# A change to a kernel

A Trainium2 kernel in raw Bass. Each change is traced through the code before it is run; then its result is given, and at the end why.

## The inputs

From the reference program:

~~~python
D_MODEL = 1024
BATCH = 1
SEQ = 256
DEPTH = 2
MEM_LEN = 256
MLA_HEADS = 8
MLA_NOPE = 64
MLA_ROPE = 32
MLA_V = 64
Q_LORA = 384
KV_LORA = 256
ROPE_THETA = 10000.0
Q_BLOCK = 128
HG_HEADS = 4
HG_KDIM = 128
HG_VDIM = 128
HG_CHUNK = 64
MEM_HEADS = 4
MEM_HDIM = 128
D_FF = 2816
N_BRANCH = 3
NORM_EPS = 1e-6
MLA_QK = MLA_NOPE + MLA_ROPE
HG_K = HG_HEADS * HG_KDIM
HG_V = HG_HEADS * HG_VDIM
MEM_W = MEM_HEADS * MEM_HDIM
IN_SPLITS = (Q_LORA, KV_LORA, MLA_ROPE, HG_K, HG_K, HG_V, HG_V, MEM_W, N_BRANCH * D_MODEL)
D_IN = sum(IN_SPLITS)
CHUNK = 64
MIX_WIDTH = D_MODEL
RWKV_HEADS = 8
RWKV_HEAD_DIM = 64
RWKV_WIDTH = RWKV_HEADS * RWKV_HEAD_DIM
DECAY_LORA = 64
ICL_LORA = 64
GATE_LORA = 128
RWKV_IN = 3 * RWKV_WIDTH + DECAY_LORA + ICL_LORA + GATE_LORA
RET_HEADS = 4
RET_QK_DIM = 64
RET_V_DIM = 128
RET_QK_WIDTH = RET_HEADS * RET_QK_DIM
RET_V_WIDTH = RET_HEADS * RET_V_DIM
RET_IN = 2 * RET_QK_WIDTH + 2 * RET_V_WIDTH
PROJ_WIDTH = RWKV_IN + RET_IN
LN_X_EPS = 64e-5
def setup_inputs(seed=0):
    out = dict(first_inputs(seed))
    for name, value in second_inputs(seed + 1).items():
        if name != "x":
            out[name + "_2"] = value
    return out
def setup_inputs(seed=0):
    import zlib
    import numpy as np
    out = dict(_drawn_inputs(seed))
    spreads = {}
    factors = {'q_lat_norm': 8.0,
     'kv_lat_norm': 6.675,
     'hg_out_norm': 3.937,
     'mem_norm': 8.0,
     'ffn2_norm': 2.922,
     'k_k_2': 3.215,
     'ln_x_b_2': 8.0}
    for name, (base, spread) in spreads.items():
        noise = np.random.default_rng([zlib.crc32(name.encode()), seed]).standard_normal(out[name].shape)
        drawn = base * np.exp(spread * noise) if base else spread * noise
        out[name] = __import__('jax').numpy.asarray(drawn.astype(out[name].dtype))
    for name, factor in factors.items():
        out[name] = (out[name] * factor).astype(out[name].dtype)
    return out
~~~

## The kernel

This version passes the check below. Parts that the changes do not touch are left out, as marked.

~~~python
from contextlib import ExitStack
import concourse.bass as bass
import numpy as np
from concourse import mybir
F32 = mybir.dt.float32
F32R = mybir.dt.float32r
BF16 = mybir.dt.bfloat16
I32 = mybir.dt.int32
U8 = mybir.dt.uint8
ALU = mybir.AluOpType
ACT = mybir.ActivationFunctionType
AX = mybir.AxisListType.X
P = 128
T = 256
TT = T // P
D = 1024
DC = D // P
DEPTH = 2
FF = 2816
FP = FF // T
EPS = 1e-6
# ... lines 22 to 28 left out
RW_H, RW_N, RW_W = 8, 64, 512
CHUNK = 64
RET_H, RET_K, RET_V = 4, 64, 128
# ... lines 32 to 44 left out
    def done(self, ins, name, key=0):
# ... lines 46 to 48 left out
    def after(self, eng, name, key=0):
# ... lines 50 to 57 left out
def constants():
    parts, at, n = [], {}, 0
    def add(name, a):
        nonlocal n
        a = np.asarray(a, np.float32).reshape(P, -1)
        parts.append(a)
        at[name] = (n, a.shape[1])
        n += a.shape[1]
    i = np.arange(P)
    col, row = i[None, :], i[:, None]
# ... lines 68 to 73 stand in the diff
        rot[64 + 16 + m, 64 + m] = -1.0
        rot[64 + m, 64 + 16 + m] = 1.0
    add("rot_mla", rot)
    rot = np.zeros((P, P))
# ... lines 78 to 82 left out
    add("inv_freq", (10000.0 ** (-np.arange(0, ROPE, 2, dtype=np.float32) / ROPE)).astype(np.float32)[i % 16])
    t = np.arange(T)[None, :]
# ... lines 85 to 90 left out
    for h in (1, 2, 4, 8, 16, 32):
        pair = (row // (2 * h) == col // (2 * h))
        add(f"low{h}", pair & (row % (2 * h) >= h) & (col % (2 * h) < h))
    add("up1", (row // 2 == col // 2) & (row < col))
    half = RET_K // 2
# ... lines 96 to 121 left out
    at, n = {}, 0
# ... lines 123 to 126 left out
COL1, COL2 = columns(VEC1), columns(VEC2)
def program(nc, ins, out, plan, counted, const_at):
# ... lines 129 to 132 left out
    with ExitStack() as ctx:
        def sb(name, shape, dt=F32):
            return ctx.enter_context(nc.sbuf_tensor(name, shape, dt))
        sig = Signals(nc, ctx, plan, counted)
        sem, done, after = sig.sem, sig.done, sig.after
# ... lines 138 to 144 left out
        rms = sb("rms", [P, T])
        rms_col = sb("rms_col", [P, TT])
        var = sb("var", [P, T])
        var_col = sb("var_col", [P, TT])
        cst = sb("cst", [P, ins["constants"].shape[1]])
        hg_mask = sb("hg_mask", [P, 8, P], U8)
        vec = sb("vec", [P, DEPTH * (N1 + N2)])
        cur = sb("cur", [P, N2])
        memn = sb("memn", [P, DC, T])
        rope_cos = sb("rope_cos", [P, T])
        rope_sin = sb("rope_sin", [P, T])
# ... lines 156 to 162 stand in the diff
        def at(name, slot, shape, dt=F32):
            return nc.alloc_sbuf_tensor_at(name, [shape[0], *shape[1:]], dt, offset=base + int(slot * 4096))
        def over_x(name, slot, shape, dt=F32):
            return nc.alloc_sbuf_tensor_at(name, [shape[0], *shape[1:]], dt, offset=xg_at + int(slot * 4096))
        ps = ctx.enter_context(nc.psum_tensor("ps", [P, 8, 512], F32))
        def C(name):
            o, n = const_at[name]
            return cst[:, o:o + n]
        ident = C("ident")
# ... lines 172 to 174 left out
        unit_used = sem("unit_used")
# ... lines 176 to 191 left out
        def ring_load(sp, q, slot, dst, src):
            sp.wait_ge(lo_ready, q * 3 + slot + 1)
            sp.dma_start(dst, src).then_inc(raw_full[slot], 16)
        def split_hi(act, q, slot):
            act.wait_ge(raw_full[slot], q * 16 + 16)
            act.wait_ge(unit_used, q * 3 + slot + 1)
            nc.scalar.copy(w_hi[:, slot, :], raw[:, slot, :]).then_inc(hi_ready, 1)
        def split_lo(dve, q, slot):
            dve.wait_ge(hi_ready, q * 3 + slot + 1)
            nc.vector.tensor_tensor(w_lo[:, slot, :], raw[:, slot, :], w_hi[:, slot, :].bitcast(F32),
                                    ALU.subtract).then_inc(lo_ready, 1)
        def unit_split(pe, q, slot):
            pe.wait_ge(lo_ready, q * 3 + slot + 4)
        def unit_done(eng, q, slot):
            eng.wait_ge(unit_used, q * 3 + slot + 4)
        def mm3(out_ap, wh, wl, ah, al, first, last, moving_w=False):
            for n, (w, a) in enumerate(((wh, ah), (wh, al), (wl, ah))):
                l, r = (a, w) if moving_w else (w, a)
                mm = nc.tensor.matmul(out_ap, l, r, start=first and n == 0, stop=last and n == 2,
                                      skip_group_check=True)
# ... lines 212 to 217 stand in the diff
        def norm_act(act, n, gain, q):
            for p in range(DC // 2):
# ... lines 220 to 229 left out
            nc.scalar.activation(var_col[:, :], var_col[:, :], ACT.Sqrt).then_inc(sqrt_ready, 1)
# ... lines 231 to 235 left out
        def norm_dve(dve, n, gain, q):
# ... lines 237 to 239 left out
            for c in range(DC) if gain else ():
                dve.wait_ge(xhi_ready, n * 8 + c + 1)
                nc.vector.scalar_tensor_tensor(out=x_lo[:, c, :], in0=x[:, c, :], scalar=gain(c),
                                               in1=x_hi[:, c, :].bitcast(F32), op0=ALU.mult,
                                               op1=ALU.subtract).then_inc(xg_ready, 1)
# ... lines 245 to 252 left out
            nc.vector.reciprocal(rms_col[:, :], var_col[:, :]).then_inc(rms_ready, 1)
# ... lines 254 to 269 left out
        def pair(bank):
            return ps[:, bank, :].rearrange("p (a t) -> p a t", a=2)
# ... lines 272 to 283 left out
        def ffn_act(act, q, f):
# ... lines 285 to 287 left out
            def high(i):
                act.wait_ge(h_done, f * FP + i + 1)
                nc.scalar.copy(h_hi[:, :, :], hid[:, :, :]).then_inc(hh_done, 1)
# ... lines 291 to 302 left out
        def ffn_dve(dve, q, f, n):
            def take_a(i, q_, slot):
                unit_done(dve, q_, slot)
                nc.vector.tensor_tensor(ta[:, :, :], pair(4), rms2, ALU.mult).then_inc(ta_done, 1)
            def take_b(i, q_, slot):
                unit_done(dve, q_, slot)
                nc.vector.tensor_tensor(tb[:, :, :], pair(5), rms2, ALU.mult).then_inc(tb_done, 1)
# ... lines 310 to 312 left out
            def low(i):
                dve.wait_ge(hh_done, f * FP + i + 1)
                nc.vector.tensor_tensor(h_lo[:, :, :], hid[:, :, :], h_hi[:, :, :].bitcast(F32),
                                        ALU.subtract).then_inc(hl_done, 1)
# ... lines 317 to 337 left out
        def ffn_pe(pe, q, f, n):
            def hidden(q_, slot, bank, first=False):
# ... lines 340 to 347 left out
                last.then_inc(unit_used, 1)
            def output(q_, slot, i, final=False):
                unit_split(pe, q_, slot)
                pe.wait_ge(hl_done, f * FP + i + 1)
                for d in range(DC):
                    for k in range(2):
                        last = mm3(ps[:, d // 2, (d % 2) * T:(d % 2 + 1) * T], *tile3(slot, k * D + d * P, P),
                                   h_hi[:, k, :], h_lo[:, k, :], False, final and k == 1 and d % 2 == 1)
                    if final and d in (1, 3, 5):
                        last.then_inc(ffn_out, 1)
                last.then_inc(unit_used, 1)
# ... lines 359 to 365 stand in the diff
                hidden(q + i - 1, 2, 4)
                pe.wait_ge(tb_done, f * FP + i)
                hidden(q + i, 0, 5)
                output(q + i, 1, i - 1)
            output(q + FP - 1, 2, FP - 1, True)
# ... lines 371 to 411 left out
        def prologue_act(act):
# ... lines 413 to 417 left out
            nc.scalar.activation(var[:, :], var[:, :], ACT.Sqrt).then_inc(mem_sqrt, 1)
# ... lines 419 to 425 left out
        def prologue_dve(dve):
# ... lines 427 to 434 left out
            for p in range(DC // 2):
                dve.wait_ge(turned_x, p + 1)
                nc.vector.tensor_copy(x[:, 2 * p:2 * p + 2, :], pair(p)).then_inc(x_new, 1)
# ... lines 438 to 440 left out
            for p in range(DC // 2):
                dve.wait_ge(turned_mem, p + 1)
                nc.vector.tensor_copy(memn[:, 2 * p:2 * p + 2, :], pair(p)).then_inc(memt_ready, 1)
            dve.wait_ge(mem_sum, 1)
            nc.vector.tensor_scalar(var[:, :], ps[:, 5, 0:T], 1.0 / D, EPS, ALU.mult, ALU.add).then_inc(mem_var, 1)
            TS, TTo = nc.vector.tensor_scalar, nc.vector.tensor_tensor
# ... lines 447 to 505 left out
        def V(ins_, key=None, then=False):
            own = vector_sig(ins_, key)
            if key is None or then:
                after(nc.vector, "vector_done", own)
        def A(ins_, key=None, then=False):
            own = scalar_sig(ins_, key)
            if key is None or then:
                after(nc.scalar, "scalar_done", own)
        def G(ins_, key=None, then=False):
            own = pool_sig(ins_, key)
            if key is None or then:
                after(nc.gpsimd, "pool_done", own)
        def need(eng, **keys):
            for name, key in keys.items():
                for k in (key if isinstance(key, list) else [key]):
                    after(eng, name + "_done", k)
        def uq_(q, j):
            return q + j // 3, j % 3
        def bank2(b):
            return ps[:, b:b + 2, :].rearrange("p b (a t) -> p (b a) t", a=2)
        def bank4(b):
            return ps[:, b:b + 4, :].rearrange("p b (a t) -> p (b a) t", a=2)
        U_C, U_HQ, U_HF, U_HI, U_MQ, U_UQ, U_UKV, U_MK, U_MV, U_HG = 0, 3, 5, 7, 9, 11, 13, 14, 16, 18
# ... lines 529 to 584 left out
        def mix1_sp(sp, l, n, q):
            w = ins["w_in"]
            def unit(j, src, k, cols):
                q_, s = uq_(q, j)
# ... lines 589 to 598 left out
            q_, s = uq_(q, U_UKV)
            sp.wait_ge(lo_ready, q_ * 3 + s + 1)
# ... lines 601 to 620 left out
        def mix1_pool(pool, l, n, q):
            norm_pool(pool, n)
            need(pool, vector="g_cum")
            for lev, h in enumerate(LEVELS + (128,)):
                if lev == 0:
                    need(pool, vector="hg_k")
                lo_, up_, mid = halves(g_cum, h)
                dl, du, _ = halves(hg_d, h)
# ... lines 629 to 632 left out
                    G(nc.gpsimd.tensor_tensor(du, up_, C("ones").unsqueeze(1).broadcast_to([P, HG_H, P]), ALU.mult),
                      ("d", lev))
# ... lines 635 to 639 left out
                kl, _, _ = halves(hg_k, h)
                _, qu, _ = halves(hg_q, h)
                ol, ou, _ = halves(hg_kq, h)
                G(nc.gpsimd.tensor_tensor(ol, dl, kl, ALU.mult))
                G(nc.gpsimd.tensor_tensor(ou, du, qu, ALU.mult), ("kq", lev))
        def mix1_act(act, l, n, q):
# ... lines 646 to 696 left out
            act.wait_ge(unit_used, q * 3 + U_UKV + 4)
# ... lines 698 to 778 left out
        def mix1_dve(dve, l, n, q):
# ... lines 780 to 785 left out
            TTo, TS, STT = nc.vector.tensor_tensor, nc.vector.tensor_scalar, nc.vector.scalar_tensor_tensor
# ... lines 787 to 965 left out
        def project(pe, q, j, cols, rhs_hi, rhs_lo, k, width, outs, first_wait=None):
            q_, s = uq_(q, j)
            unit_split(pe, q_, s)
            started = set()
            for i in range(k):
                if first_wait:
                    first_wait(i)
                for off, o, bank in outs:
                    last = mm3(o, *tile3(s, i * width + off, P), rhs_hi[:, i, :], rhs_lo[:, i, :],
                               i == 0 and bank not in started, i == k - 1)
                    started.add(bank)
            last.then_inc(unit_used, 1)
        def project_rows(pe, q, j, a_hi, a_lo, k, base_, width, outs, signal_unit=True):
            q_, s = uq_(q, j)
            unit_split(pe, q_, s)
            started = set()
            for i in range(k):
                wh, wl = tile3(s, base_ + i * width, width)
                for o, tt, bank in outs:
                    last = mm3(o, wh, wl, a_hi[:, i, tt * P:(tt + 1) * P], a_lo[:, i, tt * P:(tt + 1) * P],
                               i == 0 and bank not in started, i == k - 1, moving_w=True)
                    started.add(bank)
            if signal_unit:
# ... lines 989 to 995 stand in the diff
            def w_in(j, bank):
                project(pe, q, j, 256, x_hi, x_lo, DC, 256, cols2(bank))
            project(pe, q, 0, 256, x_hi, x_lo, DC, 256, cols2(0),
                    first_wait=lambda i: pe.wait_ge(xg_ready, n * 8 + i + 1))
            norm_pe(pe, n)
            w_in(1, 1)
            q_, s = uq_(q, 2)
            unit_split(pe, q_, s)
            for i in range(DC):
                wh, wl = tile3(s, i * 160, 160)
                mm3(ps[:, 2, 0:T], wh[:, 0:P], wl[:, 0:P], x_hi[:, i, :], x_lo[:, i, :], i == 0, False)
                last = mm3(ps[0:QK, 2, T:2 * T], wh[:, 64:160], wl[:, 64:160], x_hi[:, i, :], x_lo[:, i, :], False, i == DC - 1)
            last.then_inc(unit_used, 1)
# ... lines 1009 to 1028 left out
            for h in range(2):
                outs = [(m * QK, ps[:, 4 + 2 * h + m // 2, (m % 2) * T:(m % 2 + 1) * T][0:QK],
                         m // 2) for m in range(4)]
                q_, s = uq_(q, U_UQ + h)
# ... lines 1033 to 1037 left out
                last.then_inc(unit_used, 1)
# ... lines 1039 to 1047 left out
            q_, s = uq_(q, U_UKV)
# ... lines 1049 to 1060 left out
            last.then_inc(unit_used, 1)
# ... lines 1062 to 1153 left out
            for b in range(3):
# ... lines 1155 to 1165 left out
                hi_, lo_, key = ((oa_hi, oa_lo, "oa_lo"), (oh_hi, oh_lo, "oh_lo"), (om_hi, om_lo, "om_lo"))[b]
# ... lines 1167 to 1172 left out
            for h in range(4):
                need(pe, vector=("gate", 2, h))
                project(pe, q, U_OUT + h, 256, m_hi, m_lo, DC, 256, cols2(4 + h),
                        first_wait=(lambda i: need(pe, vector=("m_lo", i))) if h == 0 else None)
        U_R, U_K, U_V, U_LORA, U_RQK, U_RV, U_UP, U_RG, U_OUT2 = 0, 2, 4, 6, 7, 9, 11, 12, 14
        RWKV_IN = 3 * RW_W + 256
        LEVELS2 = (2, 4, 8, 16, 32)
        NCH = T // CHUNK
        pad = at("pad", 0, [P, 4, T + 1])
        shift_diff = at("shift_diff", 2, [P, 4, T])
        r_t = at("r_t", 3, [P, 4, T])
        kh_t = at("kh_t", 4, [P, 4, T])
        v_t = at("v_t", 5, [P, 4, T])
# ... lines 1186 to 1189 left out
        rate = at("rate", 9, [P, 4, T])
        g_t = at("g_t", 10, [P, 4, T])
        kk = at("kk", 11, [P, 4, T])
        kk_sq = at("kk_sq", 12, [P, 4, T])
        bonus = at("bonus", 13, [P, 4, T])
        glog = at("glog", 14, [P, 4, T])
        e_g = at("e_g", 15, [P, 4, T])
        e_ng = at("e_ng", 16, [P, 4, T])
        e_end = sb("e_end", [P, 4, NCH])
        rqk = at("rqk", 17, [P, 4, T])
        rqk_tmp = at("rqk_tmp", 18, [P, 4, T])
        ret_v = at("ret_v", 2, [P, TT, 512])
        ret_g = at("ret_g", 0, [P, 4, T])
# ... lines 1203 to 1211 stand in the diff
        n_low = [sc("n_low0", 0), sc("n_low1", 2)]
        z_up = [sc("z_up0", 5), sc("z_up1", 6)]
        z_low = [sc("z_low0", 7), sc("z_low1", 15)]
        s_rb = [sc("s_rb0", 17), sc("s_rb1", 18)]
        s_rk = [over_x("s_rk0", 0, [P, 8, P]), over_x("s_rk1", 1, [P, 8, P])]
        s_ak = [over_x("s_ak0", 2, [P, 8, P]), over_x("s_ak1", 3, [P, 8, P])]
# ... lines 1218 to 1220 left out
        w_t = at("w_t", 14, [P, 4, T])
        u_nat = at("u_nat", 0, [P, TT, 512])
# ... lines 1223 to 1232 stand in the diff
        def mix2_sp(sp, l, n, q):
            def w_in(j, c0):
                q_, s = uq_(q, j)
                ring_load(sp, q_, s, raw[:, s, :].rearrange("p (k n) -> p k n", k=DC),
# ... lines 1237 to 1241 left out
            q_, s = uq_(q, U_UP)
            sp.wait_ge(lo_ready, q_ * 3 + s + 1)
# ... lines 1244 to 1247 left out
            ring_load(sp, q_, s, raw[:, s, 512:1024], ins["g_lora_up_2"][bass.ds(l, 1), :, :].rearrange(
# ... lines 1249 to 1251 left out
            for h in range(4):
                q_, s = uq_(q, U_OUT2 + h)
                ring_load(sp, q_, s, raw[:, s, :].rearrange("p (k n) -> p k n", k=DC),
                          ins["w_out_2"][bass.ds(l, 1), :, h * 256:h * 256 + 256].rearrange(
                              "o (k p) n -> p (o k) n", p=P))
        def mask8(name):
# ... lines 1258 to 1263 stand in the diff
                    G(nc.gpsimd.tensor_tensor(n_off[tt][:, :, :], n_low[tt][:, :, :], mask8(f"low{h}"), ALU.mult),
                      ("n_off", i, tt))
        def mix2_act(act, l, n, q):
            norm_act(act, n, gain_of(1, 1), q)
            def split(j):
                split_hi(act, *uq_(q, j))
            for j in range(3, 9):
                split(j)
            need(act, vector="kk")
            A(nc.scalar.activation(kk_sq[:, :, :], kk[:, :, :], ACT.Square), "kk_sq")
# ... lines 1274 to 1282 left out
            for h in range(2):
                unit_done(act, *uq_(q, U_RV + h))
# ... lines 1285 to 1289 left out
            unit_done(act, *uq_(q, U_UP))
            for c in range(4):
                A(nc.scalar.activation(rate[:, c, :], ps[:, 6 + c // 2, (c % 2) * T:(c % 2 + 1) * T], ACT.Sigmoid,
# ... lines 1293 to 1299 stand in the diff
            A(nc.scalar.activation(glog[:, :, :], glog[:, :, :], ACT.Ln, bias=1.0), "ln")
            need(act, vector="log_sigmoid")
# ... lines 1302 to 1308 stand in the diff
            need(act, vector="ret_g")
            A(nc.scalar.activation(ret_g[:, :, :], ret_g[:, :, :], ACT.Silu), "ret_g")
            split(15)
            split(16)
# ... lines 1313 to 1321 stand in the diff
                A(nc.scalar.copy(akv[:, tt, :], ps[:, 4 + tt, :]), ("akv", tt))
            for i in range(len(LEVELS2)):
                for tt in range(TT):
                    need(act, tensor=("w1", i, tt))
                    A(nc.scalar.copy(s_ak[tt][:, :, :], heads8(2 * tt)), ("w1", i, tt))
            for tt in range(TT):
                need(act, tensor=("u0", tt))
# ... lines 1329 to 1343 stand in the diff
            return ps[:, b:b + 2, :].rearrange("p b (h t) -> p (b h) t", t=P)
        def mix2_dve(dve, l, n, q):
            norm_dve(dve, n, gain_of(1, 1), q)
            dve.wait_ge(rms_ready, n + 1)
            def split(j):
                split_lo(dve, *uq_(q, j))
            def used(j):
                unit_done(dve, *uq_(q, j))
            TTo, TS, STT = nc.vector.tensor_tensor, nc.vector.tensor_scalar, nc.vector.scalar_tensor_tensor
            def shift(src, k, dst, mu, key):
                V(TTo(pad[:, 0:k, 1:T + 1], src, rms_n(k), ALU.mult))
# ... lines 1355 to 1361 stand in the diff
            split(4)
            shift(bank2(0), 4, r_t, 0, "r")
# ... lines 1364 to 1367 left out
            shift(bank2(2), 4, kh_t, 4, "k")
# ... lines 1369 to 1385 left out
            cos4, sin4 = (C(a).unsqueeze(1).broadcast_to([P, 4, T]) for a in ("ret_cos", "ret_sin"))
            need(dve, tensor="rqk_rot")
            V(TTo(rqk_tmp[:, :, :], bank2(0), sin4, ALU.mult))
# ... lines 1389 to 1391 left out
            for c in range(4):
                V(TS(decay[:, c, :], ps[:, 4 + c // 2, (c % 2) * T:(c % 2 + 1) * T], c2("w0", c), None, ALU.add),
# ... lines 1394 to 1405 stand in the diff
                V(STT(out=bonus[:, c, :], in0=r_t[:, c, :], scalar=c2("r_k", c), in1=kh_t[:, c, :], op0=ALU.mult,
                      op1=ALU.mult), ("bonus_in", c))
            need(dve, scalar="ln")
            V(STT(out=glog[:, :, :], in0=decay[:, :, :], scalar=0.0, in1=glog[:, :, :], op0=ALU.min,
                  op1=ALU.subtract), "log_sigmoid")
            used(U_RG + 1)
            V(TTo(ret_g[:, :, :], bank2(0), rms_n(4), ALU.mult), "ret_g")
            need(dve, scalar="els")
            V(TS(glog[:, :, :], glog[:, :, :], -float(np.exp(-0.5)), None, ALU.mult))
            for c in range(4):
# ... lines 1416 to 1437 stand in the diff
            split(15)
            split(16)
# ... lines 1440 to 1449 stand in the diff
                V(TTo(n_low[tt][:, :, :], heads8(2 * tt), mask8("strict_low"), ALU.mult), ("n_low", tt), True)
                V(TTo(z_low[tt][:, :, :], n_low[tt][:, :, :], mask8("low1"), ALU.mult))
                V(TTo(z_low[tt][:, :, :], z_low[tt][:, :, :], mask8("ident"), ALU.add), ("z_low", -1, tt))
            for tt in range(TT):
                need(dve, tensor=("nt", tt))
                V(TTo(z_up[tt][:, :, :], heads8(4 + 2 * tt), mask8("up1"), ALU.mult), ("nt", tt), True)
                V(TTo(z_up[tt][:, :, :], z_up[tt][:, :, :], mask8("ident"), ALU.add), ("z_up", -1, tt))
# ... lines 1457 to 1465 left out
            for i in range(len(LEVELS2)):
                for tt in range(TT):
                    need(dve, tensor=("z", i, tt))
# ... lines 1469 to 1474 stand in the diff
                tt, rows = c // 2, slice((c % 2) * CHUNK, (c % 2 + 1) * CHUNK)
                need(dve, tensor=("u", c), scalar=("u0", tt))
                V(TTo(u_nat[rows, tt, :], ps[rows, 4 + c % 2, :], u0[rows, tt, :], ALU.add), ("u", c))
                if c < NCH - 1:
# ... lines 1479 to 1481 left out
                    V(TTo(state[:, :, :], state_new[:, :, :], e_end[:, :, c:c + 1].broadcast_to([P, 4, P]),
                          ALU.mult), ("state", c + 1))
            need(dve, tensor="y_t")
            V(nc.vector.tensor_copy(y_t[:, :, :], bank2(2)), "y_t")
            need(dve, tensor="y_sum")
# ... lines 1487 to 1504 stand in the diff
                used(U_OUT2 + h)
                nc.vector.tensor_tensor(x[:, 2 * h:2 * h + 2, :], pair(h), x[:, 2 * h:2 * h + 2, :],
                                        ALU.add).then_inc(x_new, 1)
# ... lines 1508 to 1513 stand in the diff
                    first_wait=lambda i: pe.wait_ge(xg_ready, n * 8 + i + 1))
# ... lines 1515 to 1530 left out
            q_, s = uq_(q, U_UP)
            unit_split(pe, q_, s)
            for c in range(4):
                wh, wl = tile3(s, c * P, P)
                o = lambda b: ps[:, b + c // 2, (c % 2) * T:(c % 2 + 1) * T]
                mm3(o(4), wh[0:64], wl[0:64], la_hi[0:64, 0, :], la_lo[0:64, 0, :], c % 2 == 0, c % 2 == 1)
                mm3(o(6), wh[64:P], wl[64:P], la_hi[64:P, 0, :], la_lo[64:P, 0, :], c % 2 == 0, c % 2 == 1)
                last = mm3(o(2), *tile3(s, 512 + c * P, P), la_hi[:, 1, :], la_lo[:, 1, :], c % 2 == 0, c % 2 == 1)
            last.then_inc(unit_used, 1)
            need(pe, vector="rqk_turned")
# ... lines 1541 to 1549 stand in the diff
                for i, (kt, qt) in enumerate(((0, 0), (0, 1), (1, 1))):
# ... lines 1551 to 1583 stand in the diff
                    before(tt)
                    for hp in range(2):
                        rows = slice(hp * 64, hp * 64 + 64)
                        for f in range(4):
                            last = mm(ps[:, bank + 2 * tt + hp, f * P:(f + 1) * P], a[rows, f, tt * P:(tt + 1) * P],
                                      b[rows, f, tt * P:(tt + 1) * P], f == 0, f == 3)
                    tensor_sig(last, (key, tt))
            need(pe, scalar=["k_nat", "v_nat"])
            scores(glog, rate, 0, "n", lambda tt: None)
# ... lines 1593 to 1638 left out
            for c in range(NCH):
# ... lines 1640 to 1647 left out
                if c < NCH - 1:
                    need(pe, vector=("u", c))
                    for f in range(4):
                        fc = slice(f * P, (f + 1) * P)
                        mm(ps[:, 6 + c % 2, fc], b_nat[rows, tt, fc], u_nat[rows, tt, fc], f == 0, False)
                        last = mm(ps[:, 6 + c % 2, fc], k_nat[rows, tt, fc], v_nat[rows, tt, fc], False, f == 3)
                    tensor_sig(last, ("s", c))
            need(pe, vector=("u", NCH - 1))
            for f in range(4):
                for tt in range(TT):
                    for hp in range(2):
                        h = 2 * f + hp
                        o = ps[hp * 64:hp * 64 + 64, 2 + f // 2, (f % 2) * T + tt * P:(f % 2) * T + (tt + 1) * P]
                        mm(o, u_nat[:, tt, h * 64:(h + 1) * 64], s_rb[tt][:, hp * 4 + f, :], False, False)
# ... lines 1662 to 1678 stand in the diff
        out_done = sem("out_done")
        vecs = [at(f"vec_rows{n}", 14 + n / 8, [P, P]) for n in range(3)]
# ... lines 1681 to 1741 left out
        def _(sp):
# ... lines 1743 to 1769 left out
        def _(pool):
            nc.gpsimd.memset(zero_w[:, :], 0.0)
            nc.gpsimd.memset(zero_x[:, :], 0.0).then_inc(sem("zeroed"), 1)
# ... lines 1773 to 1776 left out
        def _(act):
            act.dma_start(cst[:, :], ins["constants"]).then_inc(ld, 16)
            act.dma_start(mask_rows[:, :], ins["hg_masks"]).then_inc(ld, 16)
            act.dma_start(pos_i[:, :], ins["positions"].broadcast_to([P, T])).then_inc(ld, 16)
# ... lines 1781 to 1794 left out
        def _(dve):
# ... lines 1796 to 1798 left out
            def ffn(dve, blk, l, j, n, f, q):
                if j == 0:
                    off, w = ((0, N1), (DEPTH * N1, N2))[blk]
                    nc.vector.tensor_copy(cur[:, 0:w], vec[:, bass.ds(l * w + off, w)]).then_inc(cur_ready, 1)
# ... lines 1803 to 1805 left out
            def between():
                norm_dve(dve, mid_stage, None, None)
                dve.wait_ge(rms_ready, mid_stage + 1)
                for c in range(DC):
                    o = block_norm[0] + c
                    ins_ = nc.vector.scalar_tensor_tensor(out=x[:, c, :], in0=x[:, c, :], scalar=vec[:, o:o + 1],
# ... lines 1812 to 1830 left out
        def _(pe):
            pe.sem_inc(unit_used, 3)
# ... lines 1833 to 1851 left out
def kernel(**inputs):
    import concourse.bacc as bacc
    from concourse.bass_utils import run_bass_kernel_spmd as run
    table, const_at, masks = constants()
# ... lines 1856 to 1866 left out
~~~

## The check

Each version is built for the chip and then run in the instruction-level simulator with its race detector on. The run must end, and the outputs must be finite and agree with the reference within bounds. A version can fail by a data race, a semaphore race, a deadlock, NaN or inf, wrong values, a read of memory that it has not written, or a refusal by the build. The simulator fills memory that was never written with NaN and refuses most reads of bytes that still belong to an earlier tile.

## Change 1, to the kernel above

~~~diff
--- before.py
+++ after.py
@@ -68,6 +68,10 @@
     add("ident", row == col)
     add("ones", np.ones((P, P)))
     add("head_ones", row // 64 == col // 64)
+    half = np.stack([2 * f + i // 64 for f in range(4)], 1)
+    add("sum_pairs", half[:, :, None] == np.arange(8))
+    add("sum_whole", (half // 2)[:, :, None] == np.arange(8) // 2)
+    add("spread", half.T.reshape(1, -1) == i[:, None])
     add("causal", np.where(row >= col, 0.0, -3e38))
     rot = np.zeros((P, P))
     for m in range(16):
@@ -156,7 +160,7 @@
         lb_small = sb("lb_small", [P, 8, HG_H])
         lb_tmp = sb("lb_tmp", [P, 4, HG_H])
         zero_w = sb("zero_w", [P, P], BF16)
-        zero_x = sb("zero_x", [P, 512], BF16)
+        zero_x = sb("zero_x", [P, T], BF16)
         base = (nc.sbuf_base + 31) // 32 * 32
         slots = (nc.sbuf_usable_end - base) // 4096
         arena = sb("arena", [P, slots * 1024 + (base - nc.sbuf_base) // 4])
@@ -212,6 +216,7 @@
             return mm
         def mm(out_ap, l, r, first=True, last=True):
             return nc.tensor.matmul(out_ap, l, r, start=first, stop=last, skip_group_check=True)
+        zeros = zero_x[:, :].unsqueeze(1).broadcast_to([P, 2, T])
         def tile3(slot, off, width):
             return w_hi[:, slot, off:off + width], w_lo[:, slot, off:off + width]
         sq = at("sq", 0, [P, DC, T])
@@ -359,7 +364,7 @@
             hidden(q, 0, 4, True)
             norm_pe(pe, n)
             for b in range(4):
-                mm(ps[:, b, :], zero_w[:, :], zero_x[:, :], True, False)
+                mm(ps[:, b, :], zero_w[:, :], zeros, True, False)
             hidden(q, 1, 5)
             with pe.Fori(1, FP) as i:
                 pe.wait_ge(ta_done, f * FP + i)
@@ -989,7 +994,7 @@
                 last.then_inc(unit_used, 1)
         def keep_warm(k, bank):
             for _ in range(k):
-                mm(ps[:, bank, :], zero_w[:, :], zero_x[:, :])
+                mm(ps[:, bank, :], zero_w[:, :], zeros)
         def cols2(bank):
             return [(0, ps[:, bank, 0:T], bank), (P, ps[:, bank, T:2 * T], bank)]
         def mix1_pe(pe, l, n, q):
@@ -1203,9 +1208,8 @@
         ret_s = at("ret_s", 6, [P, RET_H, 3, P])
         o_ret = at("o_ret", 1, [P, RET_H, T])
         o_ret_sq = at("o_ret_sq", 17, [P, RET_H, T])
-        o_ret_r = at("o_ret_r", 18, [P, RET_H, T])
-        v_nat = at("v_nat", 11, [P, TT, 512])
-        k_nat = at("k_nat", 12, [P, TT, 512])
+        v_nat = at("v_nat", 12, [P, TT, 512])
+        k_nat = at("k_nat", 11, [P, TT, 512])
         b_nat = at("b_nat", 16, [P, TT, 512])
         a_nat = at("a_nat", 8, [P, TT, 512])
         sc = lambda name, slot: at(name, slot, [P, 8, P])
@@ -1223,10 +1227,12 @@
         state = at("state", 2, [P, 4, P])
         state_new = at("state_new", 2.5, [P, 4, P])
         y_t = at("y_t", 5, [P, 4, T])
-        y_stat = at("y_stat", 6, [P, 4, T])
         y_sq = at("y_sq", 7, [P, 4, T])
-        mix_hi = at("mix_hi", 15, [P, DC, T], F32R)
-        mix_lo = at("mix_lo", 17, [P, DC, T], F32R)
+        y_hi = at("y_hi", 17, [P, 4, T], F32R)
+        y_lo = at("y_lo", 18, [P, 4, T], F32R)
+        ret_hi = over_x("ret_hi", 2, [P, 4, T], F32R)
+        ret_lo = over_x("ret_lo", 3, [P, 4, T], F32R)
+        head_stat = var
         def c2(name, c):
             o = COL2[name] + c
             return cur[:, o:o + 1]
@@ -1258,6 +1264,20 @@
             return C(name).unsqueeze(1).broadcast_to([P, 8, P])
         def mix2_pool(pool, l, n, q):
             norm_pool(pool, n)
+            def bcast(name):
+                o = COL2[name]
+                return cur[:, o:o + 4].unsqueeze(2).broadcast_to([P, 4, T])
+            TT_ = nc.gpsimd.tensor_tensor
+            need(pool, scalar="e_g", vector="e_end")
+            G(TT_(r_t[:, :, :], r_t[:, :, :], e_g[:, :, :], ALU.mult), "r_hat")
+            need(pool, scalar="e_ng", vector="kk_unit")
+            G(TT_(kh_t[:, :, :], kh_t[:, :, :], e_ng[:, :, :], ALU.mult), "k_hat")
+            G(TT_(rate[:, :, :], rate[:, :, :], kk[:, :, :], ALU.mult))
+            G(TT_(rate[:, :, :], rate[:, :, :], e_ng[:, :, :], ALU.mult), "b_hat")
+            need(pool, vector="bonus")
+            G(TT_(bonus[:, :, :], bonus[:, :, :], bcast("ln_x_b"), ALU.add))
+            G(TT_(bonus[:, :, :], bonus[:, :, :], g_t[:, :, :], ALU.mult))
+            G(TT_(g_t[:, :, :], g_t[:, :, :], bcast("ln_x_w"), ALU.mult), "gate_gain")
             for i, h in enumerate(LEVELS2):
                 for tt in range(TT):
                     need(pool, tensor=("w1", i - 1, tt) if i else ("rb", TT - 1), vector=("n_low", tt))
@@ -1293,7 +1313,7 @@
                                        bias=c2("a0", c)), ("rate", c))
             A(nc.scalar.copy(g_t[:, :, :], bank2(2)), "g_t")
             need(act, vector="kk_var")
-            A(nc.scalar.activation(e_ng[:, :, :], e_ng[:, :, :], ACT.Sqrt), "kk_sqrt")
+            A(nc.scalar.activation(head_stat[0:8, :], head_stat[0:8, :], ACT.Sqrt), "kk_sqrt")
             need(act, vector="y")
             A(nc.scalar.activation(glog[:, :, :], decay[:, :, :], ACT.Abs))
             A(nc.scalar.activation(glog[:, :, :], glog[:, :, :], ACT.Exp, scale=-1.0))
@@ -1302,7 +1322,6 @@
             A(nc.scalar.activation(glog[:, :, :], glog[:, :, :], ACT.Exp), "els")
             need(act, vector="g_sum")
             A(nc.scalar.activation(e_g[:, :, :], decay[:, :, :], ACT.Exp), "e_g")
-            need(act, vector="kk_unit")
             A(nc.scalar.activation(e_ng[:, :, :], decay[:, :, :], ACT.Exp, scale=-1.0), "e_ng")
             need(act, vector="g_before")
             A(nc.scalar.activation(glog[:, :, :], glog[:, :, :], ACT.Exp), "e_gx")
@@ -1313,9 +1332,11 @@
             need(act, vector="o_ret")
             A(nc.scalar.activation(o_ret_sq[:, :, :], o_ret[:, :, :], ACT.Square), "o_ret_sq")
             need(act, vector="o_ret_var")
-            A(nc.scalar.activation(o_ret_r[:, :, :], o_ret_r[:, :, :], ACT.Sqrt), "o_ret_sqrt")
+            A(nc.scalar.activation(head_stat[0:8, :], head_stat[0:8, :], ACT.Sqrt), "o_ret_sqrt")
             for b, dst, key in ((2, v_nat, "v_nat"), (0, k_nat, "k_nat"), (4, b_nat, "b_nat"), (6, a_nat, "a_nat")):
                 need(act, tensor=key)
+                if key == "k_nat":
+                    need(act, pool="b_hat", vector="a_hat")
                 A(nc.scalar.copy(dst[:, :, :], ps[:, b:b + 2, :]), key)
             for tt in range(TT):
                 need(act, tensor=("akv", tt))
@@ -1329,15 +1350,14 @@
                 A(nc.scalar.copy(u0[:, tt, :], ps[:, tt, :]), ("u0", tt))
             need(act, tensor="w_t")
             A(nc.scalar.copy(w_t[:, :, :], bank2(2)), "w_t")
+            A(nc.scalar.copy(ret_hi[:, :, :], o_ret[:, :, :]), "ret_hi")
             need(act, vector="y_centred")
             A(nc.scalar.activation(y_sq[:, :, :], y_t[:, :, :], ACT.Square), "y_sq")
             need(act, vector="y_var")
-            A(nc.scalar.activation(y_stat[:, :, :], y_stat[:, :, :], ACT.Sqrt), "y_sqrt")
-            for c in range(DC):
-                if c < 4:
-                    need(act, vector="y_out")
-                src = y_t[:, c, :] if c < 4 else o_ret[:, c - 4, :]
-                A(nc.scalar.copy(mix_hi[:, c, :], src), ("mix_hi", c))
+            A(nc.scalar.activation(head_stat[0:8, :], head_stat[0:8, :], ACT.Sqrt), "y_sqrt")
+            for b in range(2):
+                need(act, vector=("y_out", b))
+                A(nc.scalar.copy(y_hi[:, 2 * b:2 * b + 2, :], y_t[:, 2 * b:2 * b + 2, :]), ("y_hi", b))
             for j in (17, 18, 19):
                 split(j)
         def heads8(b):
@@ -1355,7 +1375,7 @@
                 V(TTo(shift_diff[:, 0:k, :], pad[:, 0:k, 0:T], pad[:, 0:k, 1:T + 1], ALU.subtract))
                 for c in range(k):
                     V(STT(out=dst[:, c, :], in0=shift_diff[:, c, :], scalar=c2("shift_mu", mu + c),
-                          in1=pad[:, c, 1:T + 1], op0=ALU.mult, op1=ALU.add), key if c == k - 1 else None)
+                          in1=pad[:, c, 1:T + 1], op0=ALU.mult, op1=ALU.add), key if c == k - 1 else (key, c))
             V(nc.vector.memset(pad[:, :, 0:1], 0.0))
             split(3)
             used(1)
@@ -1394,12 +1414,20 @@
                   "y" if c == 3 else ("y", c))
             split(14)
             need(dve, tensor="kk_sum")
-            V(TS(e_ng[:, :, :], bank2(4), 1e-24, None, ALU.max), "kk_var")
+            V(TS(head_stat[0:8, :], ps[0:8, 4, 0:T], 1e-24, None, ALU.max), "kk_var")
+            for h in range(RET_H):
+                need(dve, tensor=("ret_s", h))
+                o, _ = const_at["ret_decay"]
+                V(TTo(ret_s[:, h, :, :], ps[:, (6, 7, 2, 3)[h], 0:3 * P].rearrange("p (b t) -> p b t", t=P),
+                      cst[:, o + h * 3 * P:o + (h + 1) * 3 * P].rearrange("p (b t) -> p b t", t=P), ALU.mult),
+                  ("ret_s", h))
             need(dve, scalar="kk_sqrt")
-            V(nc.vector.reciprocal(e_ng[:, :, :], e_ng[:, :, :]))
-            V(TTo(kk[:, :, :], kk[:, :, :], e_ng[:, :, :], ALU.mult), "kk_unit")
+            V(nc.vector.reciprocal(head_stat[0:8, :], head_stat[0:8, :]), "kk_r")
             for c in range(4):
                 need(dve, scalar=("rate", c))
+                if c == 1:
+                    need(dve, tensor="kk_spread")
+                    V(TTo(kk[:, :, :], kk[:, :, :], bank2(4), ALU.mult), "kk_unit")
                 V(TS(bonus[:, c, :], rate[:, c, :], -1.0, c2("k_a", c), ALU.add, ALU.mult))
                 V(STT(out=kh_t[:, c, :], in0=bonus[:, c, :], scalar=1.0, in1=kh_t[:, c, :], op0=ALU.add,
                       op1=ALU.mult))
@@ -1416,22 +1444,11 @@
                 V(nc.vector.tensor_tensor_scan(decay[:, c, :], C("reset64"), glog[:, c, :], 0.0, ALU.mult, ALU.add),
                   "g_sum" if c == 3 else ("g_sum", c), c == 3)
             V(TTo(glog[:, :, :], decay[:, :, :], glog[:, :, :], ALU.subtract), "g_before")
-            for h in range(RET_H):
-                need(dve, tensor=("ret_s", h))
-                o, _ = const_at["ret_decay"]
-                V(TTo(ret_s[:, h, :, :], ps[:, (6, 7, 2, 3)[h], 0:3 * P].rearrange("p (b t) -> p b t", t=P),
-                      cst[:, o + h * 3 * P:o + (h + 1) * 3 * P].rearrange("p (b t) -> p b t", t=P), ALU.mult),
-                  ("ret_s", h))
             need(dve, tensor="bonus")
             V(TTo(bonus[:, :, :], bank2(0), v_t[:, :, :], ALU.mult), "bonus")
             need(dve, scalar="e_g")
             V(nc.vector.tensor_copy(e_end[:, :, :].unsqueeze(3),
-                                    e_g[:, :, :].rearrange("p a (c t) -> p a c t", t=CHUNK)[:, :, :, CHUNK - 1:]))
-            V(TTo(r_t[:, :, :], r_t[:, :, :], e_g[:, :, :], ALU.mult), "r_hat")
-            need(dve, scalar="e_ng")
-            V(TTo(kh_t[:, :, :], kh_t[:, :, :], e_ng[:, :, :], ALU.mult), "k_hat")
-            V(TTo(rate[:, :, :], rate[:, :, :], kk[:, :, :], ALU.mult))
-            V(TTo(rate[:, :, :], rate[:, :, :], e_ng[:, :, :], ALU.mult), "b_hat")
+                                    e_g[:, :, :].rearrange("p a (c t) -> p a c t", t=CHUNK)[:, :, :, CHUNK - 1:]), "e_end")
             need(dve, scalar="e_gx")
             V(STT(out=glog[:, :, :], in0=kk[:, :, :], scalar=-1.0, in1=glog[:, :, :], op0=ALU.mult, op1=ALU.mult),
               "a_hat")
@@ -1440,10 +1457,11 @@
             need(dve, tensor="o_ret")
             V(nc.vector.tensor_copy(o_ret[:, :, :], bank2(4)), "o_ret")
             need(dve, tensor="o_ret_sum")
-            V(TS(o_ret_r[:, :, :], bank2(6), 1.0 / P, EPS, ALU.mult, ALU.add), "o_ret_var")
+            V(TS(head_stat[0:8, :], ps[0:8, 6, 0:T], 1.0 / P, EPS, ALU.mult, ALU.add), "o_ret_var")
             need(dve, scalar=["o_ret_sqrt", "ret_g"])
-            V(nc.vector.reciprocal(o_ret_r[:, :, :], o_ret_r[:, :, :]))
-            V(TTo(o_ret[:, :, :], o_ret[:, :, :], o_ret_r[:, :, :], ALU.mult))
+            V(nc.vector.reciprocal(head_stat[0:8, :], head_stat[0:8, :]), "o_ret_r")
+            need(dve, tensor="o_ret_spread")
+            V(TTo(o_ret[:, :, :], o_ret[:, :, :], bank2(6), ALU.mult), "o_ret_norm", True)
             V(TTo(o_ret[:, :, :], o_ret[:, :, :], ret_g[:, :, :], ALU.mult), "ret_out", True)
             for tt in range(TT):
                 need(dve, tensor=("n", tt))
@@ -1469,6 +1487,8 @@
                     V(TTo(z_up[tt][:, :, :], z_up[tt][:, :, :], heads8(4 + 2 * tt), ALU.add), ("z_up", i, tt))
                     if i < len(LEVELS2) - 1:
                         V(TTo(z_low[tt][:, :, :], z_low[tt][:, :, :], heads8(2 * tt), ALU.add), ("z_low", i, tt))
+            need(dve, scalar="ret_hi")
+            V(TTo(ret_lo[:, :, :], o_ret[:, :, :], ret_hi[:, :, :].bitcast(F32), ALU.subtract), "ret_lo")
             head4 = C("head_ones").unsqueeze(1).broadcast_to([P, 4, P])
             V(nc.vector.memset(state[:, :, :], 0.0), ("state", 0))
             for c in range(NCH):
@@ -1487,18 +1507,19 @@
             V(STT(out=y_t[:, :, :], in0=bank2(4), scalar=-1.0 / RW_N, in1=y_t[:, :, :], op0=ALU.mult, op1=ALU.add),
               "y_centred")
             need(dve, tensor="y_sq_sum")
-            V(TS(y_stat[:, :, :], bank2(6), 1.0 / RW_N, 64e-5, ALU.mult, ALU.add), "y_var")
+            V(TS(head_stat[0:8, :], ps[0:8, 6, 0:T], 1.0 / RW_N, 64e-5, ALU.mult, ALU.add), "y_var")
             need(dve, scalar="y_sqrt")
-            V(nc.vector.reciprocal(y_stat[:, :, :], y_stat[:, :, :]))
-            V(TTo(y_t[:, :, :], y_t[:, :, :], y_stat[:, :, :], ALU.mult))
-            for c in range(4):
-                V(TS(y_t[:, c, :], y_t[:, c, :], c2("ln_x_w", c), c2("ln_x_b", c), ALU.mult, ALU.add))
-            V(TTo(y_t[:, :, :], y_t[:, :, :], bonus[:, :, :], ALU.add))
-            V(TTo(y_t[:, :, :], y_t[:, :, :], g_t[:, :, :], ALU.mult), "y_out")
-            for c in range(DC):
-                need(dve, scalar=("mix_hi", c))
-                src = y_t[:, c, :] if c < 4 else o_ret[:, c - 4, :]
-                V(TTo(mix_lo[:, c, :], src, mix_hi[:, c, :].bitcast(F32), ALU.subtract), ("mix_lo", c))
+            V(nc.vector.reciprocal(head_stat[0:8, :], head_stat[0:8, :]), "y_r")
+            need(dve, tensor="y_spread", pool="gate_gain")
+            for b in range(2):
+                half = y_t[:, 2 * b:2 * b + 2, :]
+                V(TTo(half, half, pair(6 + b), ALU.mult))
+                V(TTo(half, half, g_t[:, 2 * b:2 * b + 2, :], ALU.mult))
+                V(TTo(half, half, bonus[:, 2 * b:2 * b + 2, :], ALU.add), ("y_out", b))
+            for b in range(2):
+                need(dve, scalar=("y_hi", b))
+                V(TTo(y_lo[:, 2 * b:2 * b + 2, :], y_t[:, 2 * b:2 * b + 2, :],
+                      y_hi[:, 2 * b:2 * b + 2, :].bitcast(F32), ALU.subtract), ("y_lo", b))
             for h in range(4):
                 if h:
                     split(16 + h)
@@ -1508,6 +1529,34 @@
         def heads4(b):
             return ps[:, b, :].rearrange("p (h t) -> p h t", t=P)
         def mix2_pe(pe, l, n, q):
+            def naturals(src, bank, key):
+                for tt in range(TT):
+                    for f in range(4):
+                        last = nc.tensor.transpose(ps[:, bank + tt, f * P:(f + 1) * P],
+                                                   src[:, f, tt * P:(tt + 1) * P], ident)
+                tensor_sig(last, key)
+            def head_sums(kind, src, bank, key):
+                for f in range(4):
+                    last = mm(ps[0:8, bank, 0:T], C("sum_" + kind)[:, 8 * f:8 * f + 8], src[:, f, :], f == 0, f == 3)
+                tensor_sig(last, key)
+            def head_spread(bank, ready, key):
+                need(pe, vector=ready)
+                for f in range(4):
+                    last = mm(ps[:, bank + f // 2, (f % 2) * T:(f % 2 + 1) * T],
+                              C("spread")[0:8, f * P:(f + 1) * P], head_stat[0:8, :], f % 2 == 0, f % 2 == 1)
+                tensor_sig(last, key)
+            def output(h, chunks, wait=False):
+                q_, s = uq_(q, U_OUT2 + h)
+                unit_split(pe, q_, s)
+                for c in chunks:
+                    hi_, lo_ = (y_hi, y_lo) if c < 4 else (ret_hi, ret_lo)
+                    if wait and c % 2 == 0:
+                        need(pe, vector=("y_lo", c // 2))
+                    for off, o, _ in cols2(h):
+                        last = mm3(o, *tile3(s, c * 256 + off, P), hi_[:, c % 4, :], lo_[:, c % 4, :],
+                                   c == 4 and off == 0, c == 3)
+                if 3 in chunks:
+                    last.then_inc(unit_used, 1)
             def w_in(j, bank):
                 project(pe, q, j, 256, x_hi, x_lo, DC, 256, cols2(bank))
             project(pe, q, 0, 256, x_hi, x_lo, DC, 256, cols2(0),
@@ -1541,9 +1590,7 @@
             w_in(U_RG, 0)
             w_in(U_RG + 1, 1)
             need(pe, vector="y", scalar="kk_sq")
-            for b in range(2):
-                last = mm(ps[:, 4 + b, :], C("head_ones"), kk_sq[:, 2 * b:2 * b + 2, :])
-            tensor_sig(last, "kk_sum")
+            head_sums("pairs", kk_sq, 4, "kk_sum")
             need(pe, scalar=[("rate", 3), "g_t"])
             for h in range(RET_H):
                 rows = slice((h % 2) * 64, (h % 2 + 1) * 64)
@@ -1551,33 +1598,30 @@
                     last = mm(ps[:, (6, 7, 2, 3)[h], i * P:(i + 1) * P], rqk[rows, 2 + h // 2, kt * P:(kt + 1) * P],
                               rqk[rows, h // 2, qt * P:(qt + 1) * P], i == 0, i == 2)
                 tensor_sig(last, ("ret_s", h))
+            keep_warm(8, 5)
+            head_spread(4, "kk_r", "kk_spread")
+            need(pe, vector=[("ret_s", 3)])
+            naturals(v_t, 2, "v_nat")
+            keep_warm(20, 6)
             need(pe, vector=[("bonus_in", 3), "ret_g"])
             for b in range(2):
                 last = mm(ps[:, b, :], C("head_ones"), bonus[:, 2 * b:2 * b + 2, :])
             tensor_sig(last, "bonus")
-            need(pe, vector=[("ret_s", 3), "kk_var"])
+            need(pe, vector="kk_unit")
             for h in range(RET_H):
                 o = ps[:, 4 + h // 2, (h % 2) * T:(h % 2 + 1) * T]
                 v = lambda tt: ret_v[:, tt, h * P:(h + 1) * P]
                 mm(o, v(0), ret_s[:, h, 0:2, :], h % 2 == 0, False)
                 last = mm(o[:, P:T], v(1), ret_s[:, h, 2, :], False, h % 2 == 1)
             tensor_sig(last, "o_ret")
-            def naturals(src, bank, key):
-                for tt in range(TT):
-                    for f in range(4):
-                        last = nc.tensor.transpose(ps[:, bank + tt, f * P:(f + 1) * P],
-                                                   src[:, f, tt * P:(tt + 1) * P], ident)
-                tensor_sig(last, key)
-            naturals(v_t, 2, "v_nat")
             need(pe, scalar="o_ret_sq")
-            for b in range(2):
-                last = mm(ps[:, 6 + b, :], C("ones"), o_ret_sq[:, 2 * b:2 * b + 2, :])
-            tensor_sig(last, "o_ret_sum")
-            need(pe, vector=["bonus", "k_hat"])
+            head_sums("whole", o_ret_sq, 6, "o_ret_sum")
+            need(pe, vector="bonus", pool="k_hat")
             naturals(kh_t, 0, "k_nat")
-            need(pe, vector=["b_hat", "o_ret"])
+            need(pe, vector="o_ret", pool="b_hat")
             naturals(rate, 4, "b_nat")
-            need(pe, vector=["a_hat", "o_ret_var"])
+            head_spread(6, "o_ret_r", "o_ret_spread")
+            need(pe, vector=["a_hat", "o_ret_norm"])
             naturals(glog, 6, "a_nat")
             def scores(a, b, bank, key, before):
                 for tt in range(TT):
@@ -1662,17 +1706,20 @@
                         last = mm(o, v_nat[:, tt, h * 64:(h + 1) * 64], s_rk[tt][:, hp * 4 + f, :], False,
                                   f % 2 == 1 and tt == 1)
             tensor_sig(last, "y_t")
+            need(pe, vector="ret_lo")
+            output(0, range(4, 8))
             need(pe, vector="y_t")
             for b in range(2):
                 last = mm(ps[:, 4 + b, :], C("head_ones"), y_t[:, 2 * b:2 * b + 2, :])
             tensor_sig(last, "y_sum")
+            output(1, range(4, 8))
             need(pe, scalar="y_sq")
-            for b in range(2):
-                last = mm(ps[:, 6 + b, :], C("head_ones"), y_sq[:, 2 * b:2 * b + 2, :])
-            tensor_sig(last, "y_sq_sum")
-            for h in range(4):
-                project(pe, q, U_OUT2 + h, 256, mix_hi, mix_lo, DC, 256, cols2(h),
-                        first_wait=(lambda i: need(pe, vector=("mix_lo", i))) if h == 0 else None)
+            head_sums("pairs", y_sq, 6, "y_sq_sum")
+            output(2, range(4, 8))
+            head_spread(6, "y_r", "y_spread")
+            for h in range(3):
+                output(h, range(4), h == 0)
+            output(3, [4, 5, 6, 7, 0, 1, 2, 3])
         ld = sem("loaded_once")
         ld_x = sem("loaded_x")
         ld_mem = sem("loaded_mem")
~~~

### Trace

1. Hunks in order.
- constants: adds `sum_pairs` and `sum_whole` (32 columns each) and `spread` (512).
- `zero_x` shrinks to [P,256]; `zeros` is a [P,2,256] step-0 view, used in the FFN and `keep_warm`.
- Layout: `v_nat` to slot 12, `k_nat` to 11; `o_ret_r`, `y_stat`, `mix_hi`, `mix_lo` go; `y_hi`/`y_lo` at 17/18, `ret_hi`/`ret_lo` at over_x 2/3, `head_stat = var`.
- Pool: takes r_hat, k_hat, b_hat and the bonus/gate products.
- ACT: three sqrt on `head_stat[0:8]`; `kk_unit` wait gone; new waits before k_nat; `ret_hi` and `y_hi` copies.
- DVE: per-chunk shift keys, `ret_s` earlier, reciprocals on 8 rows, `kk_unit` inside c==1, `ret_lo`, new y tail.
- PE: `head_sums`, `head_spread`, `keep_warm(8,5)` and `(20,6)`, v_nat earlier, output split into ret chunks then y chunks.

2. Constants. `half[i,f] = 2f + i//64`, shape (128,4). `sum_pairs` is [128,4,8]; slice `8*f:8*f+8` sends row i of chunk f to head 2f+i//64. `sum_whole` compares f with m//2, so outputs 2f and 2f+1 both hold chunk f's sum. `spread` compares head with partition in [128,512]; slice f returns row 2f+i//64 to partition i. For f=3, i=127 that is row 7. The later `half = RET_K // 2` rebinds after use. Values agree with the old `head_ones` and `ones` sums.

3. Space. Constants grow 576*4 = 2304 bytes and `zero_x` drops 512, so 1792 bytes net. The arena takes whole slots of what is left. The allocations needed for a total are left out, so no sum can be formed; slot 18 stays the highest printed use.

4. Zero operand. Is the 3-D step-0 rhs legal against `ps[:, b, :]`? It streams 2*256 = 512 bf16 columns into one 2 KiB bank; a step of 0 lies in a later dim, dim 0 is still one row per partition, and the memset writes all 256 elements. The moving operand is only read.

5. kk chain. PE writes `ps[0:8,4,0:T]` and signals kk_sum. DVE writes `head_stat` from it (kk_var), ACT takes Sqrt, DVE reciprocal signals kk_r, and PE `head_spread(4,...)` waits kk_r. Could PE and DVE wait on each other? Before kk_r DVE handles `ret_s` 0..3, whose matmuls precede the spread on PE and need only ACT's rate 3 and g_t. DVE c=0 needs rate 0; at c=1 it needs kk_spread, already permitted by kk_r. No cycle. `keep_warm(8,5)` writes bank 5, whose last reader is DVE's decay add, covered by `vector="y"`.

6. PSUM bits. By the Trainium skill's PSUM page, start clears a bank's bits on the quadrants written. In `head_sums` f=0 starts, f=1,2,3 add. In `head_spread` f=0 starts bank 4 on all four quadrants, f=1 lands on cleared columns 256..511; f=2,3 repeat in bank 5. Stale bits from the 8-row sum are cleared too.

7. `ret_s` earlier. It fills 6144 bytes, slots 6 to 7.5. Does it hit the live decay buffer? Decay's slot is left out, but the passing order wrote `ret_s` after g_sum while ACT still had to read decay for e_g and e_ng with nothing between, so decay cannot lie there. `rqk` is ready by `rqk_turned`. `keep_warm(20,6)` follows `need ("ret_s",3)`, so bank 6's DVE reader is finished.

8. Pool products. Does k_hat start before kh_t is final, since kk_unit now precedes c=1..3? Pool first waits `vector="e_end"`, which DVE issues after every bonus_in. r_t's readers are also past. `rate*kk` has no key, so it waits for itself before `*e_ng`. g_t from ACT precedes e_g on that queue. The bonus product waits `"bonus"`, after PE read its input. All operands are SBUF, legal for GpSimd.

9. Slot reuse. k_nat overwrites kk (slot 11): ACT waits `pool="b_hat", vector="a_hat"`, which cover the last two kk readers. v_nat overwrites kk_sq (12), read by PE before v_nat's transposes. b_nat over e_ng (16) follows the same b_hat wait. z_low1 over e_g (15): DVE waits tensor n, PE is behind `pool="b_hat"`, and r_hat is earlier on that count. e_ng no longer holds the norm, so dropping ACT's kk_unit wait leaves no reader exposed.

10. r_hat's consumers. PE once had it through `a_hat`; now b_hat comes after r_hat and k_hat on the Pool count. The same-count order covers it for the later score matmuls.

11. o_ret. PE sums in bank 6, DVE forms o_ret_var, ACT sqrt, DVE o_ret_r, PE spreads into 6/7, DVE multiplies (`o_ret_norm`), and only then a_nat goes to 6/7. b_nat before it needs b_hat and o_ret. ACT is not blocked: v_nat comes after o_ret_sqrt. Rewriting `head_stat` for o_ret_var follows PE's kk_spread read, awaited by DVE.

12. ret_hi/ret_lo lie on s_ak0/s_ak1. ACT copies after `tensor="w_t"`, later on PE than the level matmuls reading s_ak; DVE writes ret_lo after ret_hi. The printed tail of PE uses s_rb and s_rk, not s_ak. The next norm's x_lo writes are on DVE, behind `used(U_OUT2+3)`. Which of x_hi/x_lo owns over_x 2/3 is left out; if x_hi did, early norm writes could meet output(3).

13. Output by hand. h=0: chunks 4..7 start bank 0 at c=4, off=0; off=128 overwrites cleared columns; later chunks 0..3 add, and c=3 releases unit 14. Units 15 and 16 are split beforehand; their high split needs counts 3q+16 and 3q+17, that is, units through 12 and 13 used. Unit 17 needs 3q+18, met when unit 14 finishes in `output(0, range(4))`; DVE's split(17) follows used(14). PE asks for unit 17 last. Releases come in order 14,15,16,17. Bank 2 is touched after `vector="y_t"`; banks 0/1 had their u0 copies consumed before u.

14. y tail. y*(g*w) + (bonus+b)*g equals the old form. y_hi/y_lo over s_rb follow the y matmuls. Half b of y_t is written while ACT reads the other half. Could y_hi wait forever? ACT needs only ("y_out",b). The wait ("y_lo", c//2) serves chunks 0,1 then 2,3.

15. Shift keys. Chunks c<k-1 lose their own wait, but write distinct rows; the final key sits later on the same in-order queue, as with ("rate",3) covering 0..2. The pad writes of the next two shifts overwrite inputs of earlier queue entries behind `need(dve, vector="r")` and `need(dve, vector="k")`.

16. No fault follows from the printed lines. The riskiest new access is Pool's use and ACT's overwrite of kk and e_ng, closed by `need(act, pool="b_hat", vector="a_hat")`. Residual doubt is the unseen space total and the x_hi/x_lo layout. The forecast is a pass.

Verdict before the run: it passes the check (chance of passing: 77 in 100).

### Result

The version passed the check.

## Why change 1 passed

A near version failed with a data race:

~~~text
RaceCondition: Single-core race (core 0)
WRITE(v_nat_127) without proper synchronization with prior op READ(kk_114) which is Pool instruction #111, but this WRITE is only synchronized with Pool instructions through #108.
Prior Instruction I-1331 :  PL TensorTensor out=[dt.float32@rate_112_set:[[1024, 128], [1, 1024]]] in=[dt.float32@rate_112_set:[[1024, 128], [1, 1024]], dt.float32@kk_114_set:[[1024, 128], [1, 1024]]] op=AluOpType.mult  update:S[pool_done]++1
Current Instruction I-2779 : ACT TensorCopy wait:S[tensor_done]>=R[Activation_tmp_2776] out=[dt.float32@v_nat_127_set:[[1024, 128], [1, 1024]]] in=[dt.float32@ps_set+1024:[[4096, 128], [1, 1024]]]  update:S[scalar_done]++1
~~~

From that version to this one:

~~~diff
--- before.py
+++ after.py
@@ -1209,6 +1209,6 @@
         o_ret = at("o_ret", 1, [P, RET_H, T])
         o_ret_sq = at("o_ret_sq", 17, [P, RET_H, T])
-        v_nat = at("v_nat", 11, [P, TT, 512])
-        k_nat = at("k_nat", 12, [P, TT, 512])
+        v_nat = at("v_nat", 12, [P, TT, 512])
+        k_nat = at("k_nat", 11, [P, TT, 512])
         b_nat = at("b_nat", 16, [P, TT, 512])
         a_nat = at("a_nat", 8, [P, TT, 512])
@@ -1336,4 +1336,6 @@
             for b, dst, key in ((2, v_nat, "v_nat"), (0, k_nat, "k_nat"), (4, b_nat, "b_nat"), (6, a_nat, "a_nat")):
                 need(act, tensor=key)
+                if key == "k_nat":
+                    need(act, pool="b_hat", vector="a_hat")
                 A(nc.scalar.copy(dst[:, :, :], ps[:, b:b + 2, :]), key)
             for tt in range(TT):
~~~

The easiest break was slot 11. `kk` sits there, and this change moves one of its last readers onto another engine: Pool now runs `G(TT_(rate[:, :, :], rate[:, :, :], kk[:, :, :], ALU.mult))`, while ACT copies the transposed tensors from PSUM into slots 11 and 12.

In the near version `v_nat` had slot 11. PE issues `naturals(v_t, 2, "v_nat")` early, after only the `kk_r` and `("ret_s", 3)` waits, and ACT waited for `tensor=key` alone. The message shows it: WRITE(v_nat_127) against READ(kk_114) by Pool instruction #111, with ACT synchronized with Pool only through #108.

Two edits close this. `v_nat` goes to slot 12, over `kk_sq`, whose PE readers are the `head_sums("pairs", kk_sq, 4, "kk_sum")` matmuls, issued before the `v_nat` transposes that ACT waits for. `k_nat` goes to slot 11, behind `need(act, pool="b_hat", vector="a_hat")`. The `b_hat` product follows Pool's `kk` read and, being unkeyed, that read is waited for by Pool itself; `a_hat` is DVE's last `kk` read. The deciding rule comes from the message and the code: a write over another engine's operand needs a wait that covers that read's completion.

On a chip. No chip run of this version is shown, and a pass in the simulator leaves that open.

The trace in hindsight. The forecast was right. Step 9 decided it: it named ACT's overwrite of `kk`, quoted the `b_hat`/`a_hat` wait and placed `v_nat` over `kk_sq`.

Step 10 holds: `naturals(rate, 4, "b_nat")` waits for `pool="b_hat"` before the scores. Step 13's count holds too: `split_hi` waits for `q * 3 + slot + 1`, giving 3q+18 for unit 17, and units 0 to 14 are 15 releases, which with the initial 3 give 3q+18.

Steps 3, 7 and 12 leaned on left-out lines; the pass settles the space total, and the layout for the simulator only.

To carry over. When an operand's last reads move to another engine, check every buffer that shares its slot: the overwriting engine must wait for the new reader's completion, and an early-issued copy is the first to examine.
